# A change to a kernel

A Trainium2 kernel in Tile. Each change is traced through the code before it is run; then its result is given, and at the end why.

## The inputs

From the reference program:

~~~python
D_MODEL = 1024
BATCH = 1
SEQ = 4096
DEPTH = 1
ATTN_HEADS = 8
ATTN_KV_HEADS = 2
ATTN_HEAD_DIM = 64
Q_PER_KV = ATTN_HEADS // ATTN_KV_HEADS
WINDOW = 128
ATTN_BLOCK = WINDOW
ATTN_WIDTH = ATTN_HEADS * ATTN_HEAD_DIM
KV_WIDTH = ATTN_KV_HEADS * ATTN_HEAD_DIM
HGRN_HEADS = 4
HGRN_KEY_DIM = 128
HGRN_VAL_DIM = 128
HGRN_WIDTH = HGRN_HEADS * HGRN_VAL_DIM
HGRN_KEY_WIDTH = HGRN_HEADS * HGRN_KEY_DIM
HGRN_CHUNK = 32
MIX_WIDTH = ATTN_WIDTH + HGRN_WIDTH
IN_SPLITS = [ATTN_WIDTH, KV_WIDTH, KV_WIDTH, HGRN_KEY_WIDTH, HGRN_KEY_WIDTH, HGRN_WIDTH, HGRN_WIDTH]
IN_WIDTH = sum(IN_SPLITS)
N_GROUPS = 4
EXPERTS_PER_GROUP = 8
N_EXPERTS = N_GROUPS * EXPERTS_PER_GROUP
TOP_K = 2
EXPERT_FF = D_MODEL // 4
NORM_EPS = 1e-6
NEG_INF = -1e30
kernel_name = "hymba_swa_sink_hgrn2_hmoe_layer"
_drawn_inputs = setup_inputs
def setup_inputs(seed: int = 0) -> dict:
    key = jax.random.key(seed)
    ks = jax.random.split(key, 24)
    f32 = jnp.float32
    L, D = DEPTH, D_MODEL
    def nrm(k, shape, scale):
        return jax.random.normal(k, shape, f32) * scale
    return {
        "x": nrm(ks[0], (BATCH, SEQ, D), 1.0),
        "c": nrm(ks[1], (BATCH, D), 1.0),
        "ln1_pre": 1.0 + nrm(ks[2], (L, D), 0.02),
        "ln1_post": 1.0 + nrm(ks[3], (L, D), 0.02),
        "ln2_pre": 1.0 + nrm(ks[4], (L, D), 0.02),
        "ln2_post": 1.0 + nrm(ks[5], (L, D), 0.02),
        "w_ada": nrm(ks[6], (L, D, 6 * D), 0.25 * D ** -0.5),
        "b_ada": nrm(ks[7], (L, 6 * D), 0.01),
        "w_in": nrm(ks[8], (L, D, IN_WIDTH), D ** -0.5),
        "attn_sinks": nrm(ks[9], (L, ATTN_HEADS), 0.5),
        "attn_out_norm": 1.0 + nrm(ks[10], (L, ATTN_WIDTH), 0.02),
        "hgrn_lb": nrm(ks[11], (L + 1, HGRN_KEY_WIDTH), 0.1),
        "hgrn_out_norm": 1.0 + nrm(ks[12], (L, HGRN_WIDTH), 0.02),
        "w_out": nrm(ks[13], (L, MIX_WIDTH, D), MIX_WIDTH ** -0.5),
        "w_router_group": nrm(ks[14], (L, D, N_GROUPS), D ** -0.5),
        "b_router_group": nrm(ks[15], (L, N_GROUPS), 0.01),
        "w_router_expert": nrm(ks[16], (L, D, N_EXPERTS), D ** -0.5),
        "b_router_expert": nrm(ks[17], (L, N_EXPERTS), 0.01),
        "w_exp_gate": nrm(ks[18], (L, N_EXPERTS, D, EXPERT_FF), D ** -0.5),
        "w_exp_up": nrm(ks[19], (L, N_EXPERTS, D, EXPERT_FF), D ** -0.5),
        "w_exp_down": nrm(ks[20], (L, N_EXPERTS, EXPERT_FF, D), EXPERT_FF ** -0.5),
    }
def setup_inputs(seed=0):
    import zlib
    import numpy as np
    out = dict(_drawn_inputs(seed))
    spreads = {}
    factors = {'ln1_pre': 4.386,
     'ln1_post': 5.681,
     'ln2_post': 29.891,
     'attn_sinks': 26.608,
     'attn_out_norm': 5.927,
     'hgrn_lb': 8.0,
     'hgrn_out_norm': 7.603,
     'b_router_group': 8.0,
     'b_router_expert': 5.51}
    for name, (base, spread) in spreads.items():
        noise = np.random.default_rng([zlib.crc32(name.encode()), seed]).standard_normal(out[name].shape)
        drawn = base * np.exp(spread * noise) if base else spread * noise
        out[name] = __import__('jax').numpy.asarray(drawn.astype(out[name].dtype))
    for name, factor in factors.items():
        out[name] = (out[name] * factor).astype(out[name].dtype)
    return out
~~~

## The kernel

This version passes the check below. Parts that the changes do not touch are left out, as marked.

~~~python
import math
from contextlib import ExitStack
import concourse.bass as bass
import concourse.tile as tile
from concourse import mybir
from concourse.masks import make_identity
from concourse._compat import with_exitstack
F32 = mybir.dt.float32
F16 = mybir.dt.float16
FR = mybir.dt.float32r
BF = mybir.dt.bfloat16
I32 = mybir.dt.int32
# ... lines 13 to 19 left out
P = 128
D = 1024
KC = D // P
# ... lines 23 to 191 left out
class Layer:
# ... lines 193 to 235 left out
    def setup(self, ctx):
# ... lines 237 to 245 left out
        self.list_d = d.tile([4 * T, 1], I32, name="list_d")
# ... lines 247 to 249 left out
        cst = self.cst = ctx.enter_context(tc.tile_pool(name="cst", bufs=1))
        self.ident = cst.tile([P, P], F32, name="ident")
        make_identity(nc, self.ident)
        self.mhalf = cst.tile([P, 4], F32, name="mhalf")
        nc.vector.memset(self.mhalf, -0.5)
        self.cum = cst.tile([P, 36], BF, name="cum")
        self.eord = cst.tile([P, 32], I32, name="eord")
        self.place = cst.tile([P, 2, 32], F32, name="place")
        self.pm = cst.tile([32, 32], F32, name="pm")
        self.cap = cst.tile([P, 32], BF, name="cap")
        self.trows = cst.tile([P, 1], I32, name="trows")
        self.spacer = cst.tile([1, 1], F32, name="spacer")
# ... lines 262 to 264 left out
    def pow2floor(self, t):
        ti = t.bitcast(I32)
        self.nc.vector.tensor_scalar(ti, ti, 0x7F800000, None, op0=ALU.bitwise_and)
    def g_ada(self, ip, pools, pm):
# ... lines 269 to 272 left out
        H = 256
# ... lines 274 to 290 left out
        nc.vector.tensor_mul(self.cs, th, cc)
        for c in range(2 * D // H):
# ... lines 293 to 295 left out
            for k in range(KC):
                nc.tensor.matmul(rows[-1][:, c % 2], self.cs[:, k:k + 1], was[c][:, k],
# ... lines 298 to 334 left out
    def g_split(self, w16h):
        nc, isw = self.nc, self.isw
        for k in range(KC):
# ... lines 338 to 353 left out
            for c in (1, 0):
                v = slice(1024 * c, 1024 * c + 1024)
# ... lines 356 to 377 left out
    def feat(self, pool, w, hT, c0):
        pj = pool.tile([P, 2 * P], F32, name="ps_j")
        for k in range(KC):
            for i, (u, v) in enumerate(((0, 0), (0, 1), (1, 0))):
                self.nc.tensor.matmul(pj, w[:, k, u, c0:c0 + P], hT[:, k, v],
# ... lines 383 to 386 left out
    def tok(self, pool, w, hT, t, c0, n):
        pj = pool.tile([P, n], F32, name="ps_j")
        for k in range(KC):
            for i, (u, v) in enumerate(((0, 0), (0, 1), (1, 0))):
                self.nc.tensor.matmul(pj, hT[:, k, v, t * P:(t + 1) * P], w[:, k, u, c0:c0 + n],
                                      start=(k == 0 and i == 0), stop=(k == KC - 1 and i == 2))
            yield 0
        self.pj = pj
    def g_side(self, mp, pool, w16a):
        nc, a = self.nc, self.a
        wav = a["w_ada"][0].rearrange("(p k) n -> p k n", k=KC)
        ones = mp.tile([P, P], F32, name="m_ones", bufs=1)
        nc.vector.memset(ones, 1.0)
        H = 256
        mods = [(i, m, gain, c) for i, (m, gain) in
                enumerate(((2, "ln1_post"), (4, "ln2_pre"), (3, None), (5, "ln2_post"))) for c in range(D // H)]
        src = [a["w_in"][0, k * P:(k + 1) * P, 256 * i:256 * i + 256] for k in range(KC) for i in range(3)]
        src += [wav[:, k, m * D + c * H:m * D + c * H + H] for i, m, gain, c in mods for k in range(KC)]
        loaded = []
        def load():
            if len(loaded) < len(src):
                w = mp.tile([P, H], F32, name="m_w", bufs=2)
                nc.sync.dma_start(w, src[len(loaded)])
                loaded.append(w)
        load()
        for k in range(KC):
            for i in range(3):
                load()
                w = loaded[3 * k + i]
                yield [w]
                sc = self.sw[:, k:k + 1]
                if i == 2:
                    self.split16(w16a[:, k, 0, 512:], w16a[:, k, 1, 512:], w, sc)
                else:
                    hi, lo = (w16a[:, k, u, 0:512].rearrange("p (j s d) -> p s j d", s=2, d=64)[:, i]
                              for u in range(2))
                    self.split16(hi, lo, w.rearrange("p (j d) -> p j d", d=64), sc)
                yield 3000.0
        for n, (i, m, gain, c) in enumerate(mods):
            c0 = m * D + c * H
            acc = mp.tile([P, H], F32, name="m_acc", bufs=1)
            for k in range(KC):
                load()
                w = loaded[3 * KC + n * KC + k]
                yield [w]
                if k == 0:
                    nc.vector.tensor_scalar_mul(acc, w, self.cs[:, 0:1])
                else:
                    nc.vector.scalar_tensor_tensor(acc, w, self.cs[:, k:k + 1], acc, op0=ALU.mult, op1=ALU.add)
                yield 2500.0
            row = mp.tile([1, 2, H], F32, name="m_row", bufs=1)
            nc.scalar.dma_start(row[:, 0], a["b_ada"][:, c0:c0 + H])
            if gain:
                nc.scalar.dma_start(row[:, 1], a[gain][:, c * H:(c + 1) * H])
            yield
            pm = pool.tile([P, H], F32, name="ps_t")
            nc.tensor.matmul(pm, ones, acc, start=True, stop=True)
            r = mp.tile([1, H], F32, name="m_r", bufs=2)
            nc.vector.tensor_add(r, pm[0:1], row[:, 0])
            if m == 4:
                nc.vector.scalar_tensor_tensor(r, r, 1.0, row[:, 1], op0=ALU.add, op1=ALU.mult)
            elif gain:
                nc.vector.tensor_mul(r, r, row[:, 1])
            yield
            nc.sync.dma_start(self.mod_d[i][:, c * H:(c + 1) * H], r)
            yield 2500.0
    def sweep1(self, w16a):
        tc, nc, a, T = self.tc, self.nc, self.a, self.T
        NB = 2 * P
        NBLK = T // NB
        with ExitStack() as ctx:
            ent = ctx.enter_context
            wp = ent(tc.tile_pool(name="m_w", bufs=1))
            w16 = wp.tile([P, KC, 2, 2048], F16, name="w16h")
            cst = ent(tc.tile_pool(name="m_cst", bufs=1))
            xp = ent(tc.tile_pool(name="m_x", bufs=3))
            hp = ent(tc.tile_pool(name="m_h", bufs=2))
            sm = ent(tc.tile_pool(name="m_sm", bufs=4))
            ps_j = ent(tc.tile_pool(name="ps_j", bufs=3, space=PSUM))
            ps_t = ent(tc.tile_pool(name="ps_t", bufs=2, space=PSUM))
            ps_s = ent(tc.tile_pool(name="ps_s", bufs=2, space=PSUM))
            ps_o = ent(tc.tile_pool(name="ps_o", bufs=1, space=PSUM))
            bA, bB, self.sw, self.isw, self.cs = (cst.tile([P, KC], F32, name=n) for n in ("bA", "bB", "sw", "isw", "cs"))
            self.bA, self.bB = bA, bB
            it = self.it = self.cst.tile([P, 4], F32, name="it")
            itv, ith = self.itv, self.ith = it[:, 0:1], it[:, 2:3]
# ... lines 473 to 479 stand in the diff
            def g_const():
                yield 3000.0
                lbt = cst.tile([P, 2, 4], F32, name="lbt")
                for r in range(2):
# ... lines 484 to 493 stand in the diff
                lw = cst.tile([P, 4, 4], F32, name="lw")
                nc.vector.tensor_max(lw[:, 0], lbt[:, 0], lbt[:, 1])
                yield
                nc.vector.tensor_sub(lw[:, 1], lbt[:, 0], lw[:, 0])
                nc.vector.tensor_sub(lw[:, 2], lbt[:, 1], lw[:, 0])
                yield
                nc.scalar.activation(lw[:, 1:3], lw[:, 1:3], AF.Exp)
                yield
                nc.vector.tensor_add(lw[:, 3], lw[:, 1], lw[:, 2])
                yield
                nc.vector.reciprocal(lw[:, 3], lw[:, 3])
                nc.vector.tensor_mul(lw[:, 0], lw[:, 1], lw[:, 3])
                yield
                nc.vector.tensor_scalar(f1, lw[:, 0], -0.5, 0.5, op0=ALU.mult, op1=ALU.add)
                nc.vector.tensor_add(f0, lw[:, 0], f1)
            st = {}
            xf = a["x"][0]
            def load_x(b):
                for t in range(2):
                    x = xp.tile([P, D], F32, name="x")
                    nc.sync.dma_start(x, xf[(2 * b + t) * P:(2 * b + t + 1) * P, :])
                    st["x", 2 * b + t] = x
            def g_h(b, delay):
                yield delay
                ss = sm.tile([P, 2], F32, name="ssx")
                for t in range(2):
                    yield [st["x", 2 * b + t]]
                    if not t:
                        hT = hp.tile([P, KC, 2, NB], F16, name="hT")
                    nc.scalar.activation(hT[:, 2 * t:2 * t + 2].rearrange("p k u n -> p (k u n)"),
                                         st["x", 2 * b + t], AF.Square, accum_out=ss[:, t:t + 1])
                yield
                r = self.rstd(sm, ss, 2, D, "rx")
                yield
                for t in range(2):
                    x = st["x", 2 * b + t]
                    nc.vector.tensor_scalar_mul(x, x, r[:, t:t + 1])
                    yield
                for kk in range(KC // 2):
                    yield ["ps_t", st["x", 2 * b], st["x", 2 * b + 1]]
                    pt = ps_t.tile([P, 2, NB], F32, name="ps_t")
                    for k2 in range(2):
                        for t in range(2):
                            k = 2 * kk + k2
                            nc.tensor.transpose(pt[:, k2, t * P:(t + 1) * P],
                                                st["x", 2 * b + t][:, k * P:(k + 1) * P], self.ident)
                    while "bound" not in self.ready:
                        yield WAIT
                    hf = hp.tile([P, 2, NB], F32, name="hf", bufs=2)
                    for k2 in range(2):
                        k = 2 * kk + k2
                        nc.vector.tensor_scalar(hf[:, k2], pt[:, k2], bA[:, k:k + 1], bB[:, k:k + 1],
                                                op0=ALU.mult, op1=ALU.add)
                    yield [hf]
                    nc.scalar.activation(hT[:, 2 * kk:2 * kk + 2, 0], hf, AF.Copy)
                    yield
                    nc.gpsimd.tensor_tensor(hT[:, 2 * kk:2 * kk + 2, 1], hf, hT[:, 2 * kk:2 * kk + 2, 0],
                                            op=ALU.subtract)
                    yield [hf]
                st["hT", b] = hT
                yield [hT]
                nc.sync.dma_start(self.hT_d[b], hT)
            def g_in(b):
                while ("hT", b) not in st:
                    yield WAIT
                hT = st["hT", b]
                yield [hT]
                while b >= 2 and ("o", 2 * b - 3) not in st:
                    yield WAIT
                fs = hg.tile([P, 4, NB], F32, name="fs", bufs=2)
                for h in range(4):
                    yield from self.feat(ps_j, w16, hT, 512 + h * P)
                    th = pp.tile([P, NB], F32, name="th")
                    nc.scalar.activation(th, self.pj, AF.Tanh, scale=ith)
                    nc.vector.tensor_scalar(fs[:, h], th, f1[:, h:h + 1], f0[:, h:h + 1],
                                            op0=ALU.mult, op1=ALU.add)
                st["f", b] = fs
                qs = hg.tile([P, 4, NB], F32, name="qs", bufs=2)
                for h in range(4):
                    yield from self.feat(ps_j, w16, hT, h * P)
# ... lines 574 to 584 left out
                    iv = pp.tile([P, 512], F32, name="iv", bufs=3)
                    nc.scalar.activation(iv, self.pj, AF.Copy, scale=itv)
                    st["i", n] = iv
                    yield from self.tok(ps_j, w16, hT, t, 1536, 512)
                    th = pp.tile([P, 512], F32, name="thg")
                    nc.scalar.activation(th, self.pj, AF.Tanh, scale=ith)
                    gv = pp.tile([P, 512], F32, name="gv", bufs=3)
                    nc.vector.tensor_scalar_mul(gv, self.pj, ith)
                    nc.vector.scalar_tensor_tensor(gv, th, 1.0, gv, op0=ALU.add, op1=ALU.mult)
                    st["g", n] = gv
            def t4():
                return hg.tile([P, 4, NB], F32, name="t4", bufs=4)
            def g_hgrn(b):
                while b and ("o", 2 * b - 1) not in st or ("f", b) not in st:
                    yield WAIT
                fs = st["f", b]
                lf = t4()
                yield [fs]
                self.load_act_set(5)
                nc.scalar.activation(lf, fs, AF.Ln)
                self.load_act_set(0)
                yield [lf]
                lff = lf.rearrange("p (c h) n -> p c (h n)", c=2)
                rf = reset.rearrange("p c n -> p (c n)")
                for c in range(2):
                    nc.vector.tensor_tensor_scan(lff[:, c], rf, lff[:, c], 0.0, ALU.mult, ALU.add)
                    yield
                bs = lf.rearrange("p h (s n) -> p (h s) n", n=64)
                dt = t4()
                de = dt.rearrange("p h (s n) -> p (h s) n", n=64)
                nc.vector.tensor_tensor(de, bs, bs[:, :, 31:32].to_broadcast([P, 16, 64]), op=ALU.subtract)
                yield
                ed = t4()
                nc.scalar.activation(ed, dt, AF.Exp)
                nc.scalar.activation(dt, dt, AF.Exp, scale=-1.0)
                be = bs.rearrange("p (x s) n -> p x s n", s=2)
                ar = sm.tile([P, 8, 6], F32, name="ar", bufs=2)
                r0, r1 = be[:, :, 0, 31], be[:, :, 1, 31]
                e0, e1 = be[:, :, 0, 63], be[:, :, 1, 63]
                nc.vector.tensor_copy(ar[:, :, 0], r0)
                nc.vector.tensor_add(ar[:, :, 1], r1, e0)
                nc.vector.tensor_sub(ar[:, :, 3], e1, r1)
                nc.vector.tensor_sub(ar[:, :, 2], e0, r0)
                nc.vector.tensor_add(ar[:, :, 4], ar[:, :, 2], r1)
                nc.vector.tensor_add(ar[:, :, 2], ar[:, :, 2], e1)
                nc.vector.tensor_add(ar[:, :, 5], e0, e1)
                nc.vector.tensor_scalar(fs, fs, -1.0, 1.0, op0=ALU.mult, op1=ALU.add)
                yield [ar]
                nc.scalar.activation(ar, ar, AF.Exp)
                while ("q", b) not in st:
                    yield WAIT
                qs = st["q", b]
                yield [ed, qs]
                nc.vector.tensor_mul(qs, qs, ed)
                yield [dt, qs]
                k4 = fs.rearrange("p h (x s n) -> p (h x) s n", s=2, n=64)
                d4 = dt.rearrange("p h (x s n) -> p (h x) s n", s=2, n=64)
                kh = hg.tile([P, 8, 3, 64], F32, name="kh")
                for s in range(2):
                    nc.vector.tensor_tensor(kh[:, :, 2 * s], k4[:, :, s], d4[:, :, s], op=ALU.mult)
                    yield
                nc.vector.tensor_tensor(kh[:, :, 1], kh[:, :, 0],
                                        ar[:, :, 4:5].to_broadcast([P, 8, 64]), op=ALU.mult)
                yield
                ke = t4().rearrange("p h (x s n) -> p (h x) s n", s=2, n=64)
                qb = t4().rearrange("p h (x s n) -> p (h x) s n", s=2, n=64)
                q4 = qs.rearrange("p h (x s n) -> p (h x) s n", s=2, n=64)
                for s in range(2):
                    nc.vector.tensor_tensor(ke[:, :, s], kh[:, :, 2 * s],
                                            ar[:, :, 2 + s:3 + s].to_broadcast([P, 8, 64]), op=ALU.mult)
                    yield
                    nc.vector.tensor_tensor(qb[:, :, s], q4[:, :, s],
                                            ar[:, :, s:s + 1].to_broadcast([P, 8, 64]), op=ALU.mult)
                    yield
                for t in range(2):
                    n = 2 * b + t
                    while ("i", n) not in st:
                        yield WAIT
                    v = st["i", n]
                    pa = ps_s.tile([P, 4, P], F32, name="ps_s")
# ... lines 665 to 680 stand in the diff
                        nc.tensor.transpose(pk[:, h], ke[:, 2 * h + t].rearrange("p s n -> p (s n)"), self.ident)
                    keT = hg.tile([P, 4, P], F32, name="keT", bufs=2)
                    self.copy(keT, pk)
                    yield [keT, v]
                    S = st["S"]
                    pS = ps_s.tile([P, 4, P], F32, name="ps_s")
                    for h in range(4):
                        nc.tensor.matmul(pS[:, h], keT[:, h], v[:, h * P:(h + 1) * P], start=True, stop=True)
                    Sn = hg.tile([P, 4, P], F32, name="S", bufs=2)
                    for h in range(4):
                        nc.vector.scalar_tensor_tensor(Sn[:, h], S[:, h], ar[:, 2 * h + t, 5:6], pS[:, h],
                                                       op0=ALU.mult, op1=ALU.add)
                    st["S"] = Sn
                    yield [aT, S]
                    po = ps_o.tile([P, 4, P], F32, name="ps_o")
                    for h in range(4):
                        nc.tensor.matmul(po[:, h], aT[:, h], v[:, h * P:(h + 1) * P], start=True, stop=False)
                        nc.tensor.matmul(po[:, h], qb[:, 2 * h + t], S[:, h], start=False, stop=True)
                    while ("g", n) not in st:
                        yield WAIT
                    gv = st["g", n]
                    o2 = hg.tile([P, 4, P], F32, name="oh", bufs=2)
                    nc.scalar.activation(o2, po, AF.Square)
                    yield [o2, gv]
                    ss = sm.tile([P, 4], F32, name="ssh")
                    nc.vector.tensor_reduce(ss, o2, axis=AX.X, op=ALU.add)
                    o = hg.tile([P, 4, P], F32, name="oh", bufs=2)
                    nc.vector.tensor_tensor(o, po, gv.rearrange("p (h d) -> p h d", h=4), op=ALU.mult)
                    yield [ss]
                    r = self.rstd(sm, ss, 4, P, "rh")
                    yield
                    nc.vector.tensor_tensor(o, o, r.rearrange("p (h o) -> p h o", o=1).to_broadcast([P, 4, P]),
                                            op=ALU.mult)
                    yield
                    nc.sync.dma_start(self.hg_d[n], o.rearrange("p h d -> p (h d)"))
                    st["o", n] = True
            wv = Weave(self.clock)
            with tc.tile_pool(name="i_p", bufs=1) as ip:
                load_x(0)
                for line in (self.g_win(ip), self.g_split(w16), self.g_bound(ip), g_h(0, 0),
                             self.g_ada(ip, (ps_s, ps_j), ps_o.tile([P, 4, P], F32, name="ps_o")[:, 0])):
                    wv.add(line)
                wv.add(g_const())
                wv.finish()
            pp = ent(tc.tile_pool(name="m_p", bufs=2))
            hg = ent(tc.tile_pool(name="m_hg", bufs=1))
            S0 = hg.tile([P, 4, P], F32, name="S", bufs=2)
            nc.vector.memset(S0, 0.0)
            st["S"] = S0
            load_x(1)
            gside = self.g_side(xp, ps_t, w16a)
            def slice_side(k):
                for _, v in zip(range(k), gside):
                    yield v
            for b in range(NBLK):
                if b + 1 < NBLK:
                    wv.add(g_h(b + 1, 8000.0))
                wv.add(slice_side(-(-368 // NBLK)))
                wv.add(g_hgrn(b))
                wv.run(g_in(b))
                if b + 2 < NBLK:
                    load_x(b + 2)
            wv.add(gside)
            wv.finish()
    def sweep2(self, w16a):
        tc, nc, a, T, NT = self.tc, self.nc, self.a, self.T, self.NT
        NB = 2 * P
        NBLK = T // NB
        RB = 4
        batch = [RB * i for i in range(NT // RB)] + [NT - 2, NT]
        c16 = 2.0 ** -19
        with ExitStack() as ctx:
            ent = ctx.enter_context
            cst = ent(tc.tile_pool(name="n_cst", bufs=1))
            wp = ent(tc.tile_pool(name="n_w", bufs=1))
            hp = ent(tc.tile_pool(name="n_h", bufs=2))
            pp = ent(tc.tile_pool(name="n_p", bufs=2))
            at = ent(tc.tile_pool(name="n_at", bufs=1))
            op = ent(tc.tile_pool(name="n_o", bufs=2))
            sm = ent(tc.tile_pool(name="n_sm", bufs=2))
            rt = ent(tc.tile_pool(name="n_rt", bufs=1))
            ps_j = ent(tc.tile_pool(name="ps_j", bufs=3, space=PSUM))
            ps_t = ent(tc.tile_pool(name="ps_t", bufs=2, space=PSUM))
            ps_s = ent(tc.tile_pool(name="ps_s", bufs=2, space=PSUM))
# ... lines 765 to 771 left out
            qsc = cst.tile([P, 2], F32, name="qsc")
            nc.vector.tensor_scalar_mul(qsc[:, 1:2], self.itv, 1.0 / c16)
            nc.vector.scalar_tensor_tensor(qsc[:, 0:1], qsc[:, 1:2], 0.125, qsc[:, 1:2], op0=ALU.mult, op1=ALU.mult)
            slope = cst.tile([P, 8], F32, name="slope")
            for h in range(8):
                nc.vector.memset(slope[:, h:h + 1], -(2.0 ** -(h + 1)))
            big = cst.tile([P, 2], F32, name="big")
# ... lines 779 to 781 left out
            distm = cst.tile([P, 2 * P], F32, name="distm")
            dist = op.tile([P, 2 * P], F32, name="ym", bufs=3)
            far = op.tile([P, 2 * P], F32, name="ym", bufs=3)
            nc.gpsimd.iota(dist, pattern=[[-1, 2 * P]], base=P, channel_multiplier=1,
# ... lines 786 to 788 left out
            nc.vector.tensor_scalar(far, dist, float(P), big[:, 0:1], op0=ALU.is_ge, op1=ALU.mult)
            nc.vector.tensor_add(distm, distm, far)
            sinkb = cst.tile([P, 8], F32, name="sinkb")
            nc.scalar.dma_start(sinkb, self.bcast(a["attn_sinks"], 8))
            jp = op.tile([P, P], I32, name="ym", bufs=3)
            nc.gpsimd.iota(jp, pattern=[[1, P]], base=0, channel_multiplier=-1)
            before = cst.tile([P, P], BF, name="before")
            nc.vector.tensor_scalar(before, jp, 0.0, None, op0=ALU.is_gt)
            ones = cst.tile([P, P], BF, name="ones")
            nc.vector.memset(ones, 1.0)
            down = cst.tile([P, 8], F32, name="down")
            nc.gpsimd.iota(down, pattern=[[-1, 8]], base=8, channel_multiplier=0, allow_small_or_imprecise_dtypes=True)
            idi = cst.tile([P, NT], I32, name="idi")
            nc.gpsimd.iota(idi, pattern=[[P, NT]], base=0, channel_multiplier=1)
# ... lines 803 to 808 left out
            filli = op.tile([P, T // 32], I32, name="ym", bufs=3)
# ... lines 810 to 815 left out
            br = cst.tile([P, 36], F32, name="br")
            nc.scalar.dma_start(br[:, 0:4], self.bcast(a["b_router_group"], 4))
            nc.scalar.dma_start(br[:, 4:36], self.bcast(a["b_router_expert"], 32))
            G1, A2, B2 = (cst.tile([P, D], F32, name=f"mod{i}") for i in range(3))
            for i, t in enumerate((G1, A2, B2)):
                nc.scalar.dma_start(t, self.mod_d[i].to_broadcast([P, D]))
# ... lines 822 to 824 left out
            rs = cst.tile([P, 8], F32, name="rs")
# ... lines 826 to 836 left out
            wr16 = cst.tile([P, KC, 2, 36], F16, name="wr16")
            self.split16(wr16[:, :, 0], wr16[:, :, 1], wr, rs[:, 6:7])
            gn = cst.tile([P, KC], F32, name="gn")
# ... lines 840 to 872 left out
            def g_attn(n):
# ... lines 874 to 883 left out
                for jj in range(2):
                    ps = [ps_s.tile([P, 2, 2 * P], F32, name="ps_s") for _ in range(2)]
                    for j2 in range(2):
                        for g in range(2):
                            r = slice(64 * g, 64 * g + 64)
# ... lines 889 to 939 left out
                def pv(g):
# ... lines 941 to 950 left out
                    nc.vector.tensor_tensor(o, o, den[:, 1, 4 * g:4 * g + 4].rearrange("p (h o) -> p h o", o=1)
                                            .to_broadcast([P, 4, 64]), op=ALU.mult)
# ... lines 953 to 1063 left out
            def g_route(m):
# ... lines 1065 to 1069 left out
                def bc(v, n):
                    return v.rearrange("p (b o) -> p b o", o=1).to_broadcast([P, B, n])
                def first(dst, s, v, vmax, n, fi):
                    d = down[:, 8 - n:][:, None, :].to_broadcast([P, B, n])
# ... lines 1074 to 1098 left out
                nc.vector.tensor_tensor(et, lg[:, :, 4:36].rearrange("p b (g e) -> p b e g", g=4),
                                        g1[:, :, None, :].to_broadcast([P, B, 8, 4]), op=ALU.mult)
# ... lines 1101 to 1116 left out
                for c in range(2):
                    nc.vector.tensor_tensor(oh[:, c].rearrange("p b (g e) -> p b g e", g=4),
                                            g1.rearrange("p b (g o) -> p b g o", o=1).to_broadcast([P, B, 4, 8]),
                                            o8[:, c][:, :, None, :].to_broadcast([P, B, 4, 8]), op=ALU.mult)
# ... lines 1121 to 1127 left out
                nc.tensor.matmul(pr, ones, cum[:, None, :].to_broadcast([P, B, 36]), start=False, stop=B == 1)
                for j in range(B - 1):
                    nc.tensor.matmul(pr[:, j + 1:], ones, mm[:, j:j + 1].to_broadcast([P, B - 1 - j, 36]),
# ... lines 1131 to 1134 left out
                cs = rt.tile([P, 36], BF, name="cs")
                with nc.allow_low_precision("small integers"):
                    nc.vector.tensor_reduce(cs, mm.rearrange("p b e -> p e b"), axis=AX.X, op=ALU.add)
# ... lines 1138 to 1153 left out
                sl = rt.tile([P, 3, RB], I32, name="sl", bufs=2)[:, :, :B]
# ... lines 1155 to 1166 left out
                nc.vector.tensor_add(cum, cum, cs)
# ... lines 1168 to 1182 left out
            def g_order():
# ... lines 1184 to 1196 left out
                ei, ef = cut(32, 2, I32), cut(32, 2)
                nc.gpsimd.iota(ei[:, 0:1], pattern=[[0, 1]], base=0, channel_multiplier=1)
                col, g32 = cut(32, 32), cut(32, 32)
                nc.gpsimd.iota(col, pattern=[[1, 32]], base=0, channel_multiplier=0,
                               allow_small_or_imprecise_dtypes=True)
                nc.gpsimd.iota(g32.rearrange("p (g e) -> p g e", e=8), pattern=[[1, 4], [0, 8]], base=0,
                               channel_multiplier=0, allow_small_or_imprecise_dtypes=True)
# ... lines 1204 to 1236 left out
                nc.vector.tensor_copy(ew, ef[:, 0:1].to_broadcast([32, P]))
                yield free
                pm4 = cut(32, P)
                nc.vector.tensor_copy(pm4.rearrange("p (r j) -> p r j", j=4),
                                      pm.rearrange("p (r o) -> p r o", o=1).to_broadcast([32, 32, 4]))
# ... lines 1242 to 1246 left out
                pi, pj = cut(P, 1, I32), cut(P, 1)
                nc.gpsimd.iota(pi, pattern=[[0, 1]], base=0, channel_multiplier=1)
# ... lines 1249 to 1269 left out
            nc.vector.tensor_copy(w, counts().to_broadcast([32, P]))
# ... lines 1271 to 1275 left out
    def order(self, cp, rp, rps):
# ... lines 1277 to 1283 left out
        oi = rp.tile([P, 32], I32, name="oi")
# ... lines 1285 to 1290 left out
        self.nover = cp.tile([P, 1], I32, name="nover")
# ... lines 1292 to 1304 left out
        self.tokid = cp.tile([P, P], I32, name="tok")
        nc.vector.tensor_scalar_min(self.tokid, pt[:, 0], float(T - 1))
        yield
        self.yrow = cp.tile([P, P], I32, name="yrow")
        nc.vector.tensor_tensor(self.yrow.rearrange("p (g n) -> p g n", g=4),
                                pt[:, 1].rearrange("p (g n) -> p g n", g=4),
                                gbase[:, 0:4].rearrange("p (g o) -> p g o", o=1).to_broadcast([P, 4, 32]),
# ... lines 1312 to 1314 left out
    def over(self, rp):
        nc, T, oc, eid = self.nc, self.T, self.oc, self.place[:, 0]
        pi = rp.tile([P, 1], I32, name="pi")
        nc.gpsimd.iota(pi, pattern=[[0, 1]], base=0, channel_multiplier=1)
# ... lines 1319 to 1331 left out
        nc.vector.tensor_tensor(o2[:, 2].rearrange("p (g e) -> p g e", g=4),
                                oh.rearrange("p (g e) -> p g e", g=4),
                                self.gbase[:, 0:4].rearrange("p (g o) -> p g o", o=1).to_broadcast([P, 4, 8]),
# ... lines 1335 to 1339 left out
    def list_rows(self, cp, rp):
# ... lines 1341 to 1343 left out
        nc.gpsimd.iota(q, pattern=[[P, NT]], base=0, channel_multiplier=1,
# ... lines 1345 to 1347 left out
        gi = rp.tile([P, 4], I32, name="gi")
# ... lines 1349 to 1359 left out
        for i in range(3):
            t = rp.tile([P, NT], F32, name="tq")
            nc.vector.tensor_scalar(t, q, gbase[:, i + 1:i + 2], step[:, i:i + 1], op0=ALU.is_ge, op1=ALU.mult)
# ... lines 1363 to 1365 left out
        self.lrow = cp.tile([P, NT], I32, name="lrow")
        nc.vector.tensor_copy(self.lrow, row)
    def experts(self):
# ... lines 1369 to 1373 left out
        with ExitStack() as ctx:
# ... lines 1375 to 1393 left out
            nc.scalar.dma_start(G2, self.mod_d[3].to_broadcast([P, D]))
# ... lines 1395 to 1485 left out
            with tc.For_i(0, n_over, 1) as it:
                pidx = self.over(rp)
                of = fp.tile([P, 3], F32, name="of")
                nc.sync.dma_start(of, self.over_d[bass.ds(it, 1), :].to_broadcast([P, 3]))
                oi = fp.tile([P, 4], I32, name="oi")
# ... lines 1491 to 1613 left out
            ti = cp.tile([P, NT], I32, name="ti")
# ... lines 1615 to 1661 left out
def kernel_body(ctx, tc, *args):
# ... lines 1663 to 1667 left out
    with tc.tile_pool(name="wa", bufs=1) as wpa:
# ... lines 1669 to 1695 left out
~~~

## The check

Each version is built for the chip and then run in the instruction-level simulator with its race detector on. The run must end, and the outputs must be finite and agree with the reference within bounds. A version can fail by a data race, a semaphore race, a deadlock, NaN or inf, wrong values, a read of memory that it has not written, or a refusal by the build. The simulator fills memory that was never written with NaN and refuses most reads of bytes that still belong to an earlier tile. Tile gives a tile its slot at its first write; tiles of one tag take their slots in the order in which the code first writes them, while other ready work may be reordered; a deadlock over slots is found when the kernel is built.

## Change 1, to the kernel above

~~~diff
--- before.py
+++ after.py
@@ -473,7 +473,7 @@
             self.bnd = cst.tile([P, 2, KC], F32, name="bnd")
             self.ready, self.rows = set(), {}
             reset = cst.tile([P, 8, 64], F32, name="reset")
-            mask = cst.tile([P, 4, 32], I32, name="mask")
+            mask = cst.tile([P, 2, 64], I32, name="mask")
             aTb = [cst.tile([P, 4, P], F32, name=f"aT{i}") for i in range(2)]
             f0 = cst.tile([P, 4], F32, name="f0")
             f1 = cst.tile([P, 4], F32, name="f1")
@@ -484,10 +484,10 @@
                     nc.scalar.dma_start(lbt[:, r], a["hgrn_lb"][r].rearrange("(h p) -> p h", p=P))
                 nc.vector.memset(reset, 1.0)
                 nc.vector.memset(reset[:, :, 0:1], 0.0)
-                ji = cst.tile([P, 32], I32, name="ji")
-                nc.gpsimd.iota(ji, pattern=[[1, 32]], base=0, channel_multiplier=-1)
-                for i in range(4):
-                    nc.vector.tensor_scalar(mask[:, i], ji, -32.0 * i, None, op0=ALU.is_ge)
+                ji = cst.tile([P, 64], I32, name="ji")
+                nc.gpsimd.iota(ji, pattern=[[1, 64]], base=0, channel_multiplier=-1)
+                for s in range(2):
+                    nc.vector.tensor_scalar(mask[:, s], ji, -64.0 * s, None, op0=ALU.is_ge)
                 for t in aTb:
                     nc.vector.memset(t, 0.0)
                 yield 20000.0
@@ -665,16 +665,20 @@
                     for h in range(4):
                         x = 2 * h + t
                         kx = kh[:, x].rearrange("p s n -> p (s n)")
-                        for i in range(4):
-                            m, c0 = 32 * (i + 1), 64 * (i // 2)
-                            nc.tensor.matmul(pa[0:m, h, 32 * i:32 * i + 32], kx[:, c0:c0 + m],
-                                             q4[:, x, i // 2, 32 * (i % 2):32 * (i % 2) + 32],
+                        for s in range(2):
+                            m = 32 + 64 * s
+                            nc.tensor.matmul(pa[0:m, h, 64 * s:64 * s + 64], kx[:, 64 * s:64 * s + m], q4[:, x, s],
+                                             start=True, stop=True)
+                            nc.tensor.matmul(pa[m:m + 32, h, 64 * s + 32:64 * s + 64],
+                                             kx[:, 64 * s + m:64 * s + m + 32], q4[:, x, s, 32:],
                                              start=True, stop=True)
                     aT = aTb[t]
-                    for i in range(4):
-                        m, cs = 32 * (i + 1), slice(32 * i, 32 * i + 32)
-                        nc.vector.copy_predicated(aT[0:m, :, cs], mask[0:m, i][:, None, :].to_broadcast([m, 4, 32]),
-                                                  pa[0:m, :, cs])
+                    for s in range(2):
+                        m, c0 = 32 + 64 * s, 64 * s
+                        for r, cs in ((slice(0, m), slice(c0, c0 + 64)), (slice(m, m + 32), slice(c0 + 32, c0 + 64))):
+                            nc.vector.copy_predicated(
+                                aT[r, :, cs], mask[r, s, cs.start - c0:][:, None, :]
+                                .to_broadcast([r.stop - r.start, 4, cs.stop - cs.start]), pa[r, :, cs])
                     yield 0
                     pk = ps_t.tile([P, 4, P], F32, name="ps_t")
                     for h in range(4):
~~~

### Trace

1. The diff in order.
 - `mask` goes from `[P, 4, 32]` to `[P, 2, 64]` I32, in pool `m_cst`.
 - `ji` goes from `[P, 32]` to `[P, 64]`; the iota pattern becomes `[[1, 64]]`; two compares with `-64.0 * s` replace four with `-32.0 * i`.
 - In `g_hgrn`, four matmuls per head into `pa` (tag `ps_s`, one bank) become two pairs. The second of each pair writes `pa[m:m+32]`, with m = 32 or 96.
 - Four `copy_predicated` into `aT` become four with other row and column slices, two of which start at partition 32 or 96.

2. Space. `mask` is 4*32*4 = 512 bytes per partition before and 2*64*4 = 512 after. `ji` grows from 128 to 256 bytes. The total cannot be formed from the printed lines, and the growth of 128 bytes is small. `pa` stays `[P, 4, P]` F32, 4*128*4 = 2048 bytes, exactly one bank.

3. Mask values. The iota gives ji[p, c] = c - p. For s = 0 the compare gives c - p >= 0, so p <= c. For s = 1 it gives c - p >= -64, so p <= 64 + c. With the global column j = 64s + c, both say p <= j. The old form with i gave p <= 32i + c, again p <= j. The compare runs on VectorE in fp32 with magnitudes up to 127, which are exact. Both halves are written on all 128 partitions, so every later slice of `mask` has a writer under that name.

4. Matmul shapes, head h, first t = 0, x = 2h.
 - s = 0, m = 32: output `pa[0:32, h, 0:64]`, stationary `kx[:, 0:32]`, moving `q4[:, x, 0]` of 64 columns. The second has output `pa[32:64, h, 32:64]`, stationary `kx[:, 32:64]`, moving `q4[:, x, 0, 32:]` of 32 columns.
 - s = 1, m = 96: output `pa[0:96, h, 64:128]`, stationary `kx[:, 64:160]`, moving 64 columns. The second has output `pa[96:128, h, 96:128]`, stationary `kx[:, 160:192]`, moving 32 columns.
 `kx` is `p (s n)` of `kh[:, x]`, 3*64 = 192 columns, so 192 is the exact end. The last trip, h = 3 and t = 1, has x = 7 out of 8. No index leaves its tensor.

5. Do the new stationary slices carry the right key tokens? `kh[:, :, 0]` is the s = 0 keys, `kh[:, :, 1]` those keys rescaled by `ar[:, :, 4:5]`, `kh[:, :, 2]` the s = 1 keys. For queries in half 1, rows 0:64 need slot 1 and rows 64:128 slot 2. Columns 64:160 map to rows 0:64 from slot 1 and rows 64:96 from slot 2; columns 160:192 map to rows 96:128 from slot 2. For half 0, columns 0:64 are slot 0. The old code at i = 3 used columns 64:192 for rows 0:128, the same mapping. Each product is the same pair of vectors as before, so no new exponent range appears and no new overflow.

6. Is any `pa` element read that no matmul wrote? The written set is rows 0:32 by columns 0:64, rows 32:64 by 32:64, rows 0:96 by 64:128, and rows 96:128 by 96:128. The four copies use `r` and `cs`:
 - s = 0: rows 0:32 with columns 0:64, then rows 32:64 with 32:64.
 - s = 1: rows 0:96 with 64:128, then rows 96:128 with 96:128.
 These match the written set one for one. The regions left out, such as rows 32:64 by columns 0:32, are neither read from `pa` nor written in `aT`; there `aT` keeps the zeros of `nc.vector.memset(t, 0.0)`. They all lie at p > j, where the right value is zero.

7. Mask slice shapes. The index is `mask[r, s, cs.start - c0:]`. First copy: start 0, 64 columns, broadcast to `[m, 4, 64]`. Second copy: cs.start - c0 = 32, leaving 32 columns, broadcast to `[32, 4, 32]`; `cs` is 32 wide. For row p = 40, column 45: mask[40, 0, 45] asks 45 >= 40, true. For row 100, column 97: mask[100, 1, 33] asks 33 - 100 >= -64, false, and zero stays. The causal triangle holds.

8. Can one matmul's `start=True` spoil another's result? The Trainium skill's PSUM page says that such a matmul clears the written-bits over the bank and the quadrants it writes, not the data. Each of the new matmuls is a complete group with `stop=True`; none accumulates later. In quadrant 0 the s = 1 matmul clears bits of columns 0:64, but the data stays. The sums are whole.

9. Are outputs at partitions 32 and 96 legal, and can they collide? The Trainium skill's TensorE page has the column tile follow the output's start partition, at 0, 32, 64 or 96, and a 32-row output at 32 or 96 fits one column group. The contraction is all 128 partitions for every one of these matmuls, so they share a single row tile. The bank hazard between TensorE writes is for different row tiles; different column tiles may share a bank on disjoint partitions. The pairs that do share partitions, in quadrant 0, write different columns and start and end in program order. Whether the builder infers column position 96 without help is not visible in the printed lines.

10. VectorE operands. The second copies take `mask`, `pa` and `aT` all from the same start partition, 32 or 96, with 32 rows, so no pair of inputs begins in different quadrants. Only one stream comes from PSUM. The output is F32 in SBUF, the mask is I32 as before.

11. Ordering. The four copies follow the matmuls on another engine and depend on tracked tile accesses; Tile makes the semaphores for them. `aT` is reused every second token block, and its next reader is `matmul(po[:, h], aT[:, h], ...)` after `yield [aT, S]`. The new copies write the same tile through other slices, so both the read after write and the later write after read stay tracked. Tag `ps_s` still gets one `pa` and one `pS` per t, so slot order is unchanged.

12. Weighing. Coverage, mask, key mapping and bounds all agree with the previous form element for element. The riskiest new access is the write of `pa[96:128, h, 96:128]` from a 32-column stationary. It closes on the column-tile positions that include 96 and on the equal row tile. What remains open is a builder restriction on that position, which no printed line shows. The forecast is that the version passes.

Verdict before the run: it passes the check (chance of passing: 70 in 100).

### Result

The version passed the check.

## Why change 1 passed

A near version produced NaN or inf:

~~~text
NonfiniteError: ps_s_4460 has 8 nonfinite elements, 0.0244140625%
~~~

From that version to this one:

~~~diff
--- before.py
+++ after.py
@@ -667,12 +667,17 @@
                         kx = kh[:, x].rearrange("p s n -> p (s n)")
                         for s in range(2):
-                            m = 64 * (s + 1)
+                            m = 32 + 64 * s
                             nc.tensor.matmul(pa[0:m, h, 64 * s:64 * s + 64], kx[:, 64 * s:64 * s + m], q4[:, x, s],
+                                             start=True, stop=True)
+                            nc.tensor.matmul(pa[m:m + 32, h, 64 * s + 32:64 * s + 64],
+                                             kx[:, 64 * s + m:64 * s + m + 32], q4[:, x, s, 32:],
                                              start=True, stop=True)
                     aT = aTb[t]
                     for s in range(2):
-                        m, cs = 64 * (s + 1), slice(64 * s, 64 * s + 64)
-                        nc.vector.copy_predicated(aT[0:m, :, cs], mask[0:m, s][:, None, :].to_broadcast([m, 4, 64]),
-                                                  pa[0:m, :, cs])
+                        m, c0 = 32 + 64 * s, 64 * s
+                        for r, cs in ((slice(0, m), slice(c0, c0 + 64)), (slice(m, m + 32), slice(c0 + 32, c0 + 64))):
+                            nc.vector.copy_predicated(
+                                aT[r, :, cs], mask[r, s, cs.start - c0:][:, None, :]
+                                .to_broadcast([r.stop - r.start, 4, cs.stop - cs.start]), pa[r, :, cs])
                     yield 0
                     pk = ps_t.tile([P, 4, P], F32, name="ps_t")
~~~

The place most easily broken is an exponent range. By `nc.vector.tensor_tensor(de, bs, bs[:, :, 31:32]...`, queries carry the factor exp(b_n - b_31) and keys exp(b_31 - b_m), within a segment of 64. Their product, exp(b_n - b_m), is at most 1 when the key is not later than the query. For a later key it grows with the distance, up to 63 positions in a full 64 by 64 block and at most 31 in a 32 by 32 block on the diagonal. The mask drops those elements only after the matmul.

The near version used `m = 64 * (s + 1)`. It therefore computed and read late-half keys against early-half queries: rows 32:64 by columns 0:32, and rows 96:128 by columns 64:96. Its message counts 8 nonfinite elements as 0.0244140625%, that is 8 of 32768 = 128 * 4 * 64, the size of its s = 1 read `pa[0:m, :, cs]`. The message does not name the block, but the version that passed still computes every other part of that slice from the same operands and reads it, so the bad elements lie in rows 96:128 by columns 64:96.

Here `m = 32 + 64 * s` and the second matmul over `q4[:, x, s, 32:]` leave both blocks uncomputed, and the copies leave them unread. `aT` keeps its memset zeros there. The rule comes from the code's arithmetic and the message.

The trace in hindsight. Step 5 decided it: the same vector pairs as before bring no new exponent range. Step 6 supplied the matching read set, but explained the skipped blocks only by their right value being zero; the overflow that makes skipping them necessary was not worked out.

Step 9 is false in "The pairs that do share partitions, in quadrant 0". Rows 32:64 and rows 0:96 also share quadrant 1, and the four heads' matmuls share all four quadrants. Their columns are disjoint, so the conclusion stands.

The doubt in steps 9 and 12 about a builder restriction on column position 96 is settled for the build and the simulator; a run on a chip is not run.

To carry over. When a masked block product with split exponential factors is merged into larger blocks, check the exponent range of the elements the mask will discard, since they are computed and read before the mask acts.
